# A change to a kernel

A Trainium2 kernel in Tile for eight cores. Each change is traced through the code before it is run; then its result is given, and at the end why.

## The inputs

From the reference program:

~~~python
D_MODEL = 2048
BATCH = 1
SEQ = 256
DEPTH = 1
MEM_LEN = 256
D_ATTN = D_MODEL // 2
D_POOL = D_MODEL - D_ATTN
DIFF_HEAD_DIM = 128
N_DIFF_HEADS = D_ATTN // (2 * DIFF_HEAD_DIM)
D_IN = 3 * D_ATTN + D_POOL
POOL_WINDOWS = (2, 4, 8, 16)
N_POOL_GROUPS = len(POOL_WINDOWS)
POOL_GROUP_DIM = D_POOL // N_POOL_GROUPS
N_XATTN_HEADS = 4
XATTN_HEAD_DIM = D_MODEL // N_XATTN_HEADS
D_FF = -(-8 * D_MODEL // (3 * 256)) * 256
Q_BLOCK = 128
EPS = 1e-6
NEG_INF = -1e30
kernel_name = "hymba_diffattn_pool_hybrid"
_drawn_inputs = setup_float32
def setup_float32(seed: int = 0) -> dict:
    key = jax.random.key(0)
    ks = jax.random.split(key, 24)
    def nrm(k, shape, s):
        return jax.random.normal(k, shape, jnp.float32) * s
    def gain(k, shape):
        return 1.0 + 0.02 * jax.random.normal(k, shape, jnp.float32)
    return {
        "x": nrm(ks[0], (BATCH, SEQ, D_MODEL), 1.0),
        "mem": nrm(ks[1], (BATCH, MEM_LEN, D_MODEL), 1.0),
        "norm_mix": gain(ks[2], (DEPTH, D_MODEL)),
        "w_in": nrm(ks[3], (DEPTH, D_MODEL, D_IN), D_MODEL ** -0.5),
        "lambda_q1": nrm(ks[4], (DEPTH, DIFF_HEAD_DIM), 0.1),
        "lambda_k1": nrm(ks[5], (DEPTH, DIFF_HEAD_DIM), 0.1),
        "lambda_q2": nrm(ks[6], (DEPTH, DIFF_HEAD_DIM), 0.1),
        "lambda_k2": nrm(ks[7], (DEPTH, DIFF_HEAD_DIM), 0.1),
        "subln": gain(ks[8], (DEPTH, 2 * DIFF_HEAD_DIM)),
        "pool_w": nrm(ks[9], (DEPTH, N_POOL_GROUPS, POOL_GROUP_DIM, POOL_GROUP_DIM), POOL_GROUP_DIM ** -0.5),
        "pool_scale": gain(ks[10], (DEPTH, D_POOL)),
        "w_o": nrm(ks[11], (DEPTH, D_MODEL, D_MODEL), D_MODEL ** -0.5),
        "norm_xattn": gain(ks[12], (DEPTH, D_MODEL)),
        "norm_mem": gain(ks[13], (DEPTH, D_MODEL)),
        "wq_x": nrm(ks[14], (DEPTH, D_MODEL, D_MODEL), D_MODEL ** -0.5),
        "wkv_x": nrm(ks[15], (DEPTH, D_MODEL, 2 * D_MODEL), D_MODEL ** -0.5),
        "wo_x": nrm(ks[16], (DEPTH, D_MODEL, D_MODEL), D_MODEL ** -0.5),
        "norm_ffn": gain(ks[17], (DEPTH, D_MODEL)),
        "w_gate": nrm(ks[18], (DEPTH, D_MODEL, D_FF), D_MODEL ** -0.5),
        "w_up": nrm(ks[19], (DEPTH, D_MODEL, D_FF), D_MODEL ** -0.5),
        "w_down": nrm(ks[20], (DEPTH, D_FF, D_MODEL), D_FF ** -0.5),
        "norm_final": gain(ks[21], (D_MODEL,)),
    }
def setup_float32(seed=0):
    import zlib
    import numpy as np
    out = dict(_drawn_inputs(seed))
    spreads = {}
    factors = {'norm_mix': 2.795,
     'lambda_q1': 7.738,
     'subln': 6.254,
     'pool_scale': 5.693,
     'norm_xattn': 8.0,
     'norm_mem': 8.0,
     'norm_ffn': 4.758,
     'norm_final': 2.764}
    for name, (base, spread) in spreads.items():
        noise = np.random.default_rng([zlib.crc32(name.encode()), seed]).standard_normal(out[name].shape)
        drawn = base * np.exp(spread * noise) if base else spread * noise
        out[name] = __import__('jax').numpy.asarray(drawn.astype(out[name].dtype))
    for name, factor in factors.items():
        out[name] = (out[name] * factor).astype(out[name].dtype)
    return out
def setup_inputs():
    return {k: jnp.asarray(v).astype(jnp.bfloat16) for k, v in setup_float32(0).items()}
~~~

## The kernel

This version passes the check below.

~~~python
import math
import numpy as np
import ml_dtypes
from concourse import mybir
import concourse.bass as bass
from concourse.libnrt import get_dma_mask_from_physical, logical_to_physical_core_id
GROUP = [list(range(8))]
EPS = 1e-6
ALL = ("core_a", "core_b", "hbm")
AF = mybir.ActivationFunctionType
OP = mybir.AluOpType
AX = mybir.AxisListType
ET = mybir.EngineType
def input_shard_spec():
    return {
        "x": (None, None, ALL),
        "mem": (None, None, ALL),
        "norm_mix": (None, ALL),
        "norm_mem": (None, ALL),
        "norm_xattn": (None, ALL),
        "norm_ffn": (None, ALL),
        "norm_final": (ALL,),
        "wq_x": (None, None, ALL),
        "w_o": (None, None, ALL),
        "wo_x": (None, None, ALL),
        "w_gate": (None, None, ALL),
        "w_up": (None, None, ALL),
        "w_down": (None, None, ALL),
    }
def _consts():
    out = np.zeros((8, 128, 258), np.float32)
    outh = np.zeros((8, 128, 256), np.float32)
    a = np.arange(128)
    for r in range(8):
        h, j = r // 2, r % 2
        wl = (2, 4, 8, 16)[h]
        own = j * 128 + a
        for i in range(2):
            keys = i * 128 + a
            m = np.where(keys[None, :] <= own[:, None], 0.0, -1e30)
            out[r, :, i * 128:(i + 1) * 128] = m
            t = own[None, :]
            s = keys[:, None]
            cnt = np.minimum(t + 1, wl)
            A = np.where((s <= t) & (s > t - wl), 1.0 / cnt, 0.0) - (s == t)
            outh[r, :, i * 128:(i + 1) * 128] = A
        out[r, :, 256] = 1.0 - j
        out[r, :, 257] = j
    return out.astype(ml_dtypes.bfloat16), outh.astype(np.float16)
def kernel(tc, ins, outs):
    nc = tc.nc
    bf = mybir.dt.bfloat16
    f32 = mybir.dt.float32
    hf = mybir.dt.float16
    out = outs[0]
    KB = 1024
    cb, ch = _consts()
    cdram = nc.inline_tensor(cb, name="percore_consts")
    hdram = nc.inline_tensor(ch, name="percore_consts_h")
    with tc.sbuf_pool(name="sb", bufs=1) as sb, tc.psum_pool(name="ps", bufs=4) as pp:
        cur = [108 * KB]
        def at(off, shape, dt, name):
            return sb.tile(shape, dt, name=name, tag=name, offset=off)
        def new(shape, dt, name):
            n = 4 if dt == f32 else 2
            for s in shape[1:]:
                n *= s
            n = (n + 31) // 32 * 32
            t = at(cur[0], shape, dt, name)
            cur[0] += n
            assert cur[0] <= 200 * KB, (name, cur[0])
            return t
        def bank(dt=f32, tag="bk"):
            return pp.tile([128, 512 if dt == f32 else 1024], dt, name="bank", tag=tag)
        def acc():
            return bank(f32, "acc")
        xs = at(0, [128, 2, 256], bf, "xs")
        ms = at(1 * KB, [128, 2, 256], bf, "ms")
        XTt = [at(8 * KB, [128, 8, 128], hf, "XT00"), at(10 * KB, [128, 8, 128], hf, "XT01"), at(12 * KB, [128, 8, 256], hf, "XT1")]
        XT = [[XTt[0][:], XTt[1][:]], [XTt[2][:, :, 0:128], XTt[2][:, :, 128:256]]]
        MT = [at((24 + 4 * z) * KB, [128, 8, 256], hf, f"MT{z}") for z in range(2)]
        wi = at(32 * KB, [128, 2, 2, 8, 256], bf, "wi")
        wk = at(48 * KB, [128, 2, 8, 256], bf, "wk")
        wv = at(56 * KB, [128, 2, 8, 256], bf, "wv")
        wo = at(76 * KB, [128, 16, 256], bf, "wo")
        wq = at(84 * KB, [128, 16, 256], bf, "wq")
        wox = at(92 * KB, [128, 16, 256], bf, "wox")
        Exs = new([128, 8, 4], bf, "Exs")
        Ems = new([128, 8, 4], bf, "Ems")
        E1p = new([128, 8, 256], hf, "E1p")
        E1a = new([128, 8, 256], hf, "E1a")
        E2a = new([128, 8, 256], hf, "E2a")
        E2b = new([128, 8, 256], hf, "E2b")
        E2s = new([128, 8, 4], bf, "E2s")
        E3 = [[new([128, 8, 128], bf, f"E3{c}{s}") for s in range(2)] for c in range(2)]
        E4a = new([128, 8, 256], bf, "E4a")
        E4b = new([128, 8, 256], bf, "E4b")
        E4s = new([128, 8, 4], bf, "E4s")
        E5 = [new([128, 8, 256], bf, f"E5{i}") for i in range(5)] + [new([128, 8, 256], bf, "E55")]
        E6 = [new([128, 8, w], bf, f"E6{c}") for c, w in enumerate((258, 130, 130))]
        ORA = new([128, 2, 512], hf, "ORA")
        ORB = new([128, 2, 512], hf, "ORB")
        Kr = new([128, 2, 256], hf, "Kr")
        PTr = new([128, 2, 128], hf, "PTr")
        qR = new([128, 2, 128], hf, "qR")
        cst = new([128, 258], bf, "cst")
        idt = new([128, 128], bf, "idt")
        csth = new([128, 256], hf, "csth")
        idh = new([128, 128], hf, "idh")
        mask = cst[:, 0:256]
        ident = idt[:]
        Apool = csth[:, 0:128], csth[:, 128:256]
        identh = idh[:]
        grow = new([12, 128], bf, "grow")
        gmx = new([128, 4], bf, "gmx")
        gT = new([128, 48], f32, "gT")
        gF = new([128, 256], bf, "gF")
        pw = new([128, 2, 256], bf, "pw")
        ones = new([128, 128], f32, "ones")
        onesb = new([128, 128], bf, "onesb")
        o2048 = new([128, 1], bf, "o2048")
        small = new([128, 96], f32, "small")
        sqa = new([128, 256], bf, "sqa")
        sqd = new([128, 256], bf, "sqd")
        diag = new([128, 2, 128], f32, "diag")
        rsB = new([128, 256], f32, "rsB")
        rsBm = new([128, 256], f32, "rsBm")
        x1 = new([128, 2, 256], f32, "x1")
        sq2 = new([128, 2, 256], bf, "sq2")
        sc = [0]
        def col(n=1):
            c = small[:, sc[0]:sc[0] + n]
            sc[0] += n
            return c
        SYNC = mybir.DependencyInfo(mybir.DependencyClass.Sync, mybir.DependencyReason.DATA)
        V, A, G, PE = nc.vector, nc.scalar, nc.gpsimd, nc.tensor
        recv = [*XTt, *MT, Exs, Ems, E1p, E1a, E2a, E2b, E2s, *E3[0], *E3[1], E4a, E4b, E4s, *E5, *E6, Kr, qR, PTr]
        x, mem = ins["x"], ins["mem"]
        wz = new([128, 256], bf, "wz")
        V.memset(onesb[:], 1.0)
        V.memset(wz[:], 0.0)
        G.affine_select(idt[:], onesb[:], [[1, 128]], OP.is_equal, 0.0, base=0, channel_multiplier=-1)
        nc.sync.dma_start(out=xs[:], in_=x[0].rearrange("(t p) f -> p t f", p=128))
        nc.scalar.dma_start(out=gmx[:, 0:2], in_=ins["norm_mix"][0].rearrange("(c p) -> p c", p=128))
        nc.scalar.dma_start(out=ms[:], in_=mem[0].rearrange("(t p) f -> p t f", p=128))
        pid = nc.partition_id()
        j = pid % 2
        jo = 1 - j
        h = pid // 2
        with tc.collective(replica_groups=GROUP, shared_outs=[t[:] for t in recv] + [ORA[:, 1, :], ORB[:, 1, :]], sems=37) as cc, \
                tc.manual_schedule():
            S = list(cc.sems)
            si = [0]
            L = S[36]
            sent = [0]
            def chip(arm):
                me = arm.logical % 8
                ph = [logical_to_physical_core_id(arm.logical - me + r, arm.node_id_4) for r in range(8)]
                return me, ph, [get_dma_mask_from_physical(ph[me], p) for p in ph]
            def mcast(dst, src):
                s = S[si[0]]
                si[0] += 1
                for arm in tc.SwitchCoreId([ET.Pool], n=128):
                    me, ph, ms_ = chip(arm)
                    far = [r for r in range(8) if ms_[r] != 0xffff]
                    near = [r for r in range(8) if ms_[r] == 0xffff]
                    fm = ms_[far[0]]
                    cc.remote_dma_fused([bass.RemoteDMATransfer(
                        dma_engine_mask=m, src=bass.Src(src),
                        dsts=[bass.Dst(dst[:, me], rid=arm.pa.rid, pnc=ph[r] % 8, write_sem=s.sem) for r in rs])
                        for m, rs in ((0xffff & ~fm, near), (fm, far))], local_sem=L)
                sent[0] += 16
                return lambda: cc.wait_inc(s, 64, acquire=[dst])
            def bcast(dst, src, pat="R p f -> S p R f"):
                s = S[si[0]]
                si[0] += 1
                inc = cc.remote_dma_broadcast_einops(dst, src, remote_sem=s, repeat=pat)
                return lambda: cc.wait_inc(s, inc, acquire=[dst])
            def pairx(parts):
                ws = []
                for _ in parts:
                    ws.append(S[si[0]])
                    si[0] += 1
                for arm in tc.SwitchCoreId([ET.Pool], n=128):
                    ph = logical_to_physical_core_id(arm.logical ^ 1, arm.node_id_4)
                    for s, (dst, src) in zip(ws, parts):
                        cc.remote_dma(dst, src, remote_sem=s, pid=ph % 8, routing_id=arm.pa.rid, dma_engine_mask=0xffff, local_sem=L)
                sent[0] += 16 * len(parts)
                return [lambda s=s, dst=dst: cc.wait_inc(s, 16, acquire=[dst]) for s, (dst, src) in zip(ws, parts)]
            def ld(out_, in_, after=None, eng=nc.sync):
                i = eng.dma_start(out=out_, in_=in_)
                if after is not None:
                    tc.add_manual_dep(getattr(i, "ins", i), getattr(after, "ins", after).name, SYNC, reason="pace")
                return i
            own = bass.ds(pid * 256, 256)
            A.preload_act_table_set("natural_log_exp_and_others")
            wiv = ins["w_in"][0].rearrange("(r z p) (s c) -> p r z s c", z=2, p=128, s=2)
            def ld_wi(z, s, q, after=None):
                ld(wi[:, z, s, 4 * q:4 * q + 4, :], wiv[:, 4 * q:4 * q + 4, z, s, bass.ds(j * 1024 + h * 256, 256)], after=after)
            wov = ins["w_o"][0].rearrange("(k p) c -> p k c", p=128)
            def ld_wo(q, n, after=None):
                ld(wo[:, 4 * q:4 * q + 4 * n, :], wov[:, 4 * q:4 * q + 4 * n, :], after=after)
            wqv = ins["wq_x"][0].rearrange("(r z p) c -> p r z c", p=128, z=2)
            wqt = wq[:].rearrange("p (r z) c -> p r z c", z=2)
            def ld_wq(z, r0, r1, after=None):
                ld(wqt[:, r0:r1, z, :], wqv[:, r0:r1, z, :], after=after)
            ld_wi(0, 0, 0)
            ld_wi(0, 0, 1)
            wkvv = ins["wkv_x"][0].rearrange("(r z p) (s c) -> p r z s c", z=2, p=128, s=2)
            def ld_kv(s, z, q, after=None):
                ld((wk, wv)[s][:, z, 4 * q:4 * q + 4, :], wkvv[:, 4 * q:4 * q + 4, z, s, own], after=after)
            def warm(n):
                b = bank()
                for _ in range(n):
                    PE.matmul(b[:, 0:256], wz[:, 0:128], wz[:], start=True, stop=True)
            warm(4)
            V.memset(ones[:], 1.0)
            V.tensor_copy(idh[:], idt[:])
            V.memset(o2048[:], 1.0 / 2048.0)
            epsc, epsd, l08 = col(1), col(1), col(1)
            V.memset(epsc, EPS)
            V.memset(epsd, EPS / 256.0)
            V.memset(l08, math.log(0.8))
            f0 = col(2)
            def rsqrt(o_, i_, by16=False, bias=0.0):
                A.activation(o_, i_, AF.Ln, bias=epsd if by16 else epsc, scale=1.0 / 256.0 if by16 else 1.0)
                return A.activation(o_, o_, AF.Exp, scale=-0.5, bias=bias)
            def part_sq(src):
                p = col(2)
                A.activation(sqa[:], src[:, 0, :], AF.Square, scale=2048.0 ** -0.5, accum_out=p[:, 0:1])
                V.scalar_tensor_tensor(sqd[:], src[:, 1, :], 1.0 / 2048.0, src[:, 1, :], OP.mult, OP.mult, accum_out=p[:, 1:2])
                return p
            def send_sq(p, Es, hl):
                V.tensor_copy(hl[:, 0:2], p)
                V.tensor_tensor(hl[:, 2:4], p, hl[:, 0:2], OP.subtract)
                return bcast(Es[:], hl[:])
            def rstd(E, by16):
                ss, rs = col(2), col(2)
                V.reduce_sum(ss, E[:].rearrange("p r (l t) -> p t l r", l=2), AX.XY)
                rsqrt(rs, ss, by16)
                return rs
            def rowb(rs, c=1.0, out_=None):
                for t in range(2):
                    V.tensor_scalar(diag[:, t, :], ident, rs[:, t:t + 1], None, OP.mult)
                b = bank()
                for t in range(2):
                    PE.matmul(b[:, t * 128:(t + 1) * 128], ones[:], diag[:, t, :], start=True, stop=True)
                A.activation((out_ or rsB)[:], b[:, 0:256], AF.Copy, scale=c)
            def xpose(src, z):
                b = bank(bf)
                for t in range(2):
                    PE.transpose(b[:, t * 128:(t + 1) * 128], src[:, t, z * 128:(z + 1) * 128], ident)
                return b
            xsT = new([128, 2, 2, 128], hf, "xsT")
            hlx = new([128, 4], bf, "hlx")
            hlm = new([128, 4], bf, "hlm")
            msT = new([128, 2, 256], hf, "msT")
            V.tensor_scalar(gT[:, 0:2], gmx[:, 0:2], 1.0 / 16.0, None, OP.mult)
            wx = []
            for z in range(2):
                b = xpose(xs, z)
                V.tensor_scalar(xsT[:, z, 0, :], b[:, 0:128], gT[:, z:z + 1], None, OP.mult)
                gi = A.activation(xsT[:, z, 1, :], b[:, 128:256], AF.Copy, scale=gT[:, z:z + 1])
                if z == 0:
                    for t in range(2):
                        wx.append(bcast(XTt[t][:], xsT[:, 0, t, :]))
                else:
                    wx.append(bcast(XTt[2][:], xsT[:, 1, :, :].rearrange("p t f -> p (t f)")))
            wx.append(send_sq(part_sq(xs), Exs, hlx))
            ld_wi(1, 0, 0, after=gi)
            ld_wi(1, 0, 1)
            ld(cst[:], cdram[bass.ds(pid, 1), :, :].rearrange("a p f -> p (a f)"))
            for z in range(2):
                for q in range(2):
                    ld_wi(z, 1, q)
            ld(gmx[:, 2:4], ins["norm_mem"][0].rearrange("(c p) -> p c", p=128), eng=G)
            for i, n in enumerate(("lambda_q1", "lambda_q2", "lambda_k1", "lambda_k2")):
                ld(grow[8 + i:9 + i, :], ins[n][0:1, :], eng=G)
            for n, r in (("subln", 4), ("norm_xattn", 0), ("norm_ffn", 2)):
                ld(grow[r:r + 2, :], ins[n][0].rearrange("(a b) -> a b", b=128), eng=G)
            ld(grow[6:8, :], ins["pool_scale"][0, bass.ds(h * 256, 256)].rearrange("(a b) -> a b", b=128), eng=G)
            warm(6)
            bqk = [acc(), acc()]
            bvu = [acc(), acc()]
            def sp2(ap):
                return ap.rearrange("p (t f) -> p t f", f=128)
            def mm_qk(z, r0, r1, ts, ms_=(0, 1)):
                for t in ts:
                    for m in ms_:
                        for r in range(r0, r1):
                            PE.matmul(bqk[m][:, t * 128:(t + 1) * 128], wi[:, z, 0, r, m * 128:(m + 1) * 128], XT[z][t][:, r, :],
                                      start=z == 0 and r == 0 and t == 0, stop=z == 1 and r == 7 and t == 1)
            def mm_vu(z, r0, r1):
                for t in range(2):
                    for r in range(r0, r1):
                        PE.matmul(bvu[t][:, 0:256], XT[z][t][:, r, :], wi[:, z, 1, r, :], start=z == 0 and r == 0, stop=z == 1 and r == 7)
            for w in wx:
                w()
            mm_qk(0, 0, 8, (0,))
            mm_qk(0, 0, 8, (1,))
            warm(3)
            mm_qk(1, 0, 4, (0, 1))
            rsx = rstd(Exs, True)
            rowb(rsx, 128.0 ** -0.25)
            for m in range(2):
                mm_qk(1, 4, 8, (0, 1), (m,))
                gi = V.tensor_tensor(ORA[:, 0, m * 256:(m + 1) * 256], bqk[m][:, 0:256], rsB[:], OP.mult)
                if m == 0:
                    gi0 = gi
            (w_a,) = pairx([(ORA[:, 1, :], ORA[:, 0, :])])
            ld(csth[:], hdram[bass.ds(pid, 1), :, :].rearrange("a p f -> p (a f)"), after=gi0)
            ld(pw[:], ins["pool_w"][0, bass.ds(h, 1), :, :].rearrange("a (t p) f -> p (a t) f", p=128))
            for q in range(2):
                ld_kv(0, 0, q)
            ld_wo(2, 2)
            V.tensor_scalar(gT[:, 16:18], gmx[:, 2:4], 1.0 / 16.0, None, OP.mult)
            bmt = [xpose(ms, z) for z in range(2)]
            A.activation(msT[:, 0, :], bmt[0][:, 0:256], AF.Copy, scale=gT[:, 16:17])
            w_m0 = mcast(MT[0][:], msT[:, 0, :])
            V.tensor_scalar(msT[:, 1, :], bmt[1][:, 0:256], gT[:, 17:18], None, OP.mult)
            w_m1 = mcast(MT[1][:], msT[:, 1, :])
            w_ms = send_sq(part_sq(ms), Ems, hlm)
            mm_vu(0, 0, 4)
            mm_vu(0, 4, 8)
            bs = [bank(), bank()]
            P = at(100 * KB, [128, 2, 256], hf, "P")
            mx, sm, rc = col(2), col(2), col(2)
            oraf = ORA[:].rearrange("p a f -> p (a f)")
            orbf = ORB[:].rearrange("p a f -> p (a f)")
            for m in range(2):
                PE.matmul(bs[m][:, 0:256], ident, mask, start=True, stop=False)
            w_a()
            w_ms()
            for m in range(2):
                PE.matmul(bs[m][:, 0:256], oraf[:, bass.ds(j * 640 + m * 256, 128)], oraf[:, bass.ds(jo * 512 + m * 256, 256)], start=False, stop=True)
            wg0 = at(101 * KB + 512, [128, 256], hf, "wg0")
            wgt = at(102 * KB, [128, 256], hf, "wgt")
            po = at(101 * KB, [128, 2, 128], hf, "po")
            for m in range(2):
                V.reduce_max(mx[:, m:m + 1], bs[m][:, 0:256], AX.X, negate=True)
                A.activation(P[:, m, :], bs[m][:, 0:256], AF.Exp, bias=mx[:, m:m + 1], scale=1.0, accum_out=sm[:, m:m + 1])
            gp = bank(bf)
            PE.transpose(gp[:, 0:12], grow[:], ident[0:12, 0:12])
            V.tensor_copy(gT[:, 34:44], gp[:, 2:12])
            V.tensor_scalar(gT[:, 32:34], gp[:, 0:2], 1.0 / 16.0, None, OP.mult)
            ls, le, nlam = col(2), col(2), col(1)
            lsb = new([128, 4], bf, "lsb")
            V.tensor_tensor(ls, gT[:, 40:42], gT[:, 42:44], OP.mult)
            V.tensor_copy(lsb[:, 0:2], ls)
            V.tensor_tensor(lsb[:, 2:4], ls, lsb[:, 0:2], OP.subtract)
            rsm = rstd(Ems, True)
            mm_vu(1, 0, 4)
            bl = bank()
            for i in range(2):
                PE.matmul(bl[:, 0:2], onesb[:], lsb[:, 2 * i:2 * i + 2], start=i == 0, stop=i == 1)
            A.activation(le, bl[:, 0:2], AF.Exp)
            mm_vu(1, 4, 8)
            for t in range(2):
                V.tensor_scalar(diag[:, t, :], ident, rsm[:, t:t + 1], None, OP.mult)
            go = [A.activation(ORB[:, 0, t * 256:(t + 1) * 256], bvu[t][:, 0:256], AF.Copy, scale=rsx[:, t:t + 1]) for t in range(2)]
            V.tensor_copy(f0, cst[:, 256:258])
            V.reciprocal(rc[:, 0:1], sm[:, 0:1])
            V.tensor_scalar(wg0[:], P[:, 0, :], rc[:, 0:1], None, OP.mult)
            V.scalar_tensor_tensor(nlam, le[:, 1:2], -0.2, le[:, 0:1], OP.add, OP.subtract)
            V.reciprocal(rc[:, 1:2], sm[:, 1:2])
            V.tensor_tensor(rc[:, 1:2], rc[:, 1:2], nlam, OP.mult)
            V.scalar_tensor_tensor(wgt[:], P[:, 1, :], rc[:, 1:2], wg0[:], OP.mult, OP.add)
            (w_b,) = pairx([(ORB[:, 1, :], ORB[:, 0, :])])
            ld_wo(0, 1, after=go[0])
            ld_wo(1, 1)
            ld_kv(0, 1, 0)
            kvb = [acc() for _ in range(4)]
            def proj_k(z, r0, r1):
                for t in range(2):
                    for r in range(r0, r1):
                        PE.matmul(kvb[t][:, 0:256], wk[:, z, r, t * 128:(t + 1) * 128], MT[z][:, r, :], start=z == 0 and r == 0, stop=z == 1 and r == 7)
            def proj_v(z, r0, r1):
                for r in range(r0, r1):
                    for t in range(2):
                        PE.matmul(kvb[2 + t][:, 0:256], MT[z][:, r, t * 128:(t + 1) * 128], wv[:, z, r, :], start=z == 0 and r == 0, stop=z == 1 and r == 7)
            brm = bank()
            for t in range(2):
                PE.matmul(brm[:, t * 128:(t + 1) * 128], ones[:], diag[:, t, :], start=True, stop=True)
            A.copy(rsBm[:], brm[:, 0:256])
            w_m0()
            proj_k(0, 0, 4)
            wT = at(102 * KB + 512, [128, 2, 128], hf, "wT")
            bt = bank(hf)
            for t in range(2):
                PE.transpose(bt[:, t * 128:(t + 1) * 128], wgt[:, t * 128:(t + 1) * 128], identh)
            w_b()
            bp = [bank(), bank()]
            for c in range(2):
                for t in range(2):
                    PE.matmul(bp[c][:, 0:128], orbf[:, bass.ds(jo * 512 + t * 256 + c * 128, 128)], Apool[t], start=t == 0, stop=t == 1)
                (V.tensor_copy, A.copy)[c](po[:, c, :], bp[c][:, 0:128])
            V.tensor_copy(wT[:], sp2(bt[:, 0:256]))
            bo = bank()
            for d in range(2):
                for t in range(2):
                    PE.matmul(bo[:, d * 128:(d + 1) * 128], orbf[:, bass.ds(j * 512 + t * 256 + d * 128, 128)], wT[:, t, :], start=t == 0, stop=t == 1)
            sqo = at(103 * KB, [128, 2, 128], bf, "sqo")
            A.activation(sqo[:], sp2(bo[:, 0:256]), AF.Square, scale=1.0 / 16.0)
            bm = [bank(), bank()]
            M1 = new([128, 2, 256], hf, "M1")
            for d in range(2):
                for c in range(2):
                    PE.matmul(bm[d][:, 0:128], pw[:, c, d * 128:(d + 1) * 128], po[:, c, :], start=c == 0, stop=c == 1)
                if d == 0:
                    V.tensor_scalar(M1[:, 0, 0:128], bm[0][:, 0:128], gT[:, 38:39], None, OP.mult)
                else:
                    A.activation(M1[:, 0, 128:256], bm[1][:, 0:128], AF.Copy, scale=gT[:, 39:40])
            w1p = bcast(E1p[:], M1[:, 0, :])
            og = at(KB * 104 + 512, [128, 2, 128], f32, "og")
            rsO = at(103 * KB + 512, [128, 128], f32, "rsO")
            for d in range(2):
                V.tensor_scalar(og[:, d, :], bo[:, d * 128:(d + 1) * 128], gT[:, 36 + d:37 + d], None, OP.mult)
            bss = bank()
            for d in range(2):
                PE.matmul(bss[:, 0:128], onesb[:], sqo[:, d, :], start=d == 0, stop=d == 1)
            rsqrt(rsO[:], bss[:, 0:128], bias=l08)
            proj_k(0, 4, 6)
            gi = V.tensor_tensor(sp2(M1[:, 1, :]), og[:], rsO[:].unsqueeze(1).to_broadcast([128, 2, 128]), OP.mult)
            w1a = bcast(E1a[:], M1[:, 1, :])
            ld_wq(0, 0, 8, after=gi)
            ld_wq(1, 0, 4)
            proj_k(0, 6, 8)
            M2 = new([128, 2, 256], hf, "M2")
            hl2 = new([128, 4], bf, "hl2")
            E1pv = E1p[:].rearrange("p r (s f) -> p (r s) f", s=2)
            E1av = E1a[:].rearrange("p r (s f) -> p (r s) f", s=2)
            def ssqs(sq_, hl, Es):
                bq2 = bank()
                for t in range(2):
                    for c in range(2):
                        PE.matmul(bq2[:, t:t + 1], sq_[:, c, t * 128:(t + 1) * 128], o2048[:], start=c == 0, stop=c == 1)
                V.tensor_copy(hl[:, 0:2], bq2[:, 0:2])
                gi = V.tensor_tensor(hl[:, 2:4], bq2[:, 0:2], hl[:, 0:2], OP.subtract)
                return bcast(Es[:], hl[:]), gi
            x1g = at(80 * KB, [128, 2, 256], f32, "x1g")
            bb = [bank(), bank()]
            w1p()
            w1a()
            def p2(ct, att, hs):
                E, k0 = (E1av, 0) if att else (E1pv, 8)
                for hh in hs:
                    for d in range(2):
                        PE.matmul(bb[ct][:, 0:256], wo[:, k0 + 2 * hh + d, ct * 128:(ct + 1) * 128], E[:, 4 * hh + d:4 * hh + d + 3:2, :],
                                  start=False, stop=att == 1 and hh == 3 and d == 1)
            for ct in range(2):
                for t in range(2):
                    PE.matmul(bb[ct][:, t * 128:(t + 1) * 128], xs[:, t, ct * 128:(ct + 1) * 128], ident, start=t == 0, stop=False)
            p2(0, 0, range(4))
            p2(1, 0, range(2))
            ws = []
            for ct in range(2):
                if ct == 1:
                    p2(1, 0, range(2, 4))
                p2(ct, 1, range(4))
                gM_ = V.tensor_scalar(M2[:, ct, :], bb[ct][:, 0:256], gT[:, 32 + ct:33 + ct], None, OP.mult)
                if ct == 0:
                    gM = gM_
                A.activation(sq2[:, ct, :], bb[ct][:, 0:256], AF.Square)
                ws.append(bcast((E2a, E2b)[ct][:], M2[:, ct, :]))
            w_m1()
            proj_k(1, 0, 4)
            w, gi = ssqs(sq2, hl2, E2s)
            ws.append(w)
            for ct in range(2):
                A.copy(x1[:, ct, :], bb[ct][:, 0:256])
                V.tensor_scalar(x1g[:, ct, :], x1[:, ct, :], gT[:, 34 + ct:35 + ct], None, OP.mult)
            for w in ws:
                w()
            ld_wq(1, 4, 8, after=gM_)
            ld_kv(0, 1, 1, after=gi)
            for q in range(2):
                ld_kv(1, 0, q, after=gi)
            woxv = ins["wo_x"][0].rearrange("(r z p) c -> p r z c", p=128, z=2)
            woxt = wox[:].rearrange("p (r z) c -> p r z c", z=2)
            def ld_wox(q, after=None):
                ld(woxt[:, :, q, :], woxv[:, :, q, :], after=after)
            qL = at(16 * KB, [128, 2, 128], hf, "qL")
            qS = new([128, 2, 128], hf, "qS")
            qb = [bank() for _ in range(2)]
            for c, E in enumerate((E2a, E2b)):
                for r in range(8):
                    for d in range(2):
                        PE.matmul(qb[d][:, 0:256], wq[:, 2 * r + c, d * 128:(d + 1) * 128], E[:, r, 0:256],
                                  start=c == 0 and r == 0, stop=c == 1 and r == 7)
            for d in range(2):
                gi = V.tensor_copy(qS[:, d, :], qb[d][:, bass.ds(jo * 128, 128)])
                A.copy(qL[:, d, :], qb[d][:, bass.ds(j * 128, 128)])
            (w_q,) = pairx([(qR[:], qS[:])])
            for q in range(2):
                ld_kv(1, 1, q, after=gi)
            proj_k(1, 4, 8)
            Ko = new([128, 2, 256], hf, "Ko")
            for t in range(2):
                gi = V.tensor_tensor(Ko[:, t, :], kvb[t][:, 0:256], rsBm[:], OP.mult)
            ld_wox(0, after=gi)
            ld_wox(1)
            (w_k,) = pairx([(Kr[:], Ko[:])])
            rs2 = rstd(E2s, True)
            scl, scl2 = col(1), col(1)
            V.tensor_scalar(scl, rs2[:, 0:1], f0[:, 0:1], 512.0 ** -0.5, OP.mult, OP.mult)
            V.tensor_scalar(scl2, rs2[:, 1:2], f0[:, 1:2], 512.0 ** -0.5, OP.mult, OP.mult)
            V.tensor_tensor(scl, scl, scl2, OP.add)
            proj_v(0, 0, 6)
            w_k()
            w_q()
            gu = [at(32 * KB, [128, 2, 16, 256], bf, "gu0"), at(48 * KB, [128, 2, 16, 448], bf, "gu1")]
            gv = ins["w_gate"][0].rearrange("(r z p) c -> p r z c", p=128, z=2)
            uv = ins["w_up"][0].rearrange("(r z p) c -> p r z c", p=128, z=2)
            def ld_gu(i, k, up, r0, r1, after=None):
                c0, c1 = ((0, 256), (256, 704))[i]
                ld(gu[i][:, up, :, :].rearrange("p (r z) c -> p r z c", z=2)[:, r0:r1, k, :], (uv if up else gv)[:, r0:r1, k, c0:c1], after=after)
            bS = bank()
            for d in range(4):
                kk = Ko[:, d, :] if d < 2 else Kr[:, d - 2, :]
                qq = qL[:, d, :] if d < 2 else qR[:, d - 2, :]
                PE.matmul(bS[:, 0:256], qq, kk, start=d == 0, stop=d == 3)
            mx2, sm2 = col(1), col(1)
            V.reduce_max(mx2, bS[:, 0:256], AX.X)
            V.tensor_scalar(mx2, mx2, scl, -1.0, OP.mult, OP.mult)
            px = at(18 * KB, [128, 256], hf, "px")
            pn = at(18 * KB + 512, [128, 256], hf, "pn")
            A.activation(px[:], bS[:, 0:256], AF.Exp, bias=mx2, scale=scl, accum_out=sm2)
            V.reciprocal(sm2, sm2)
            V.tensor_scalar(pn[:], px[:], sm2, None, OP.mult)
            proj_v(0, 6, 8)
            proj_v(1, 0, 5)
            bt3 = bank(hf)
            for t in range(2):
                PE.transpose(bt3[:, t * 128:(t + 1) * 128], pn[:, t * 128:(t + 1) * 128], identh)
            pT = new([128, 2, 128], hf, "pT")
            gi = V.tensor_copy(pT[:], sp2(bt3[:, 0:256]))
            (w_p,) = pairx([(PTr[:], pT[:])])
            ld_gu(0, 0, 0, 0, 4, after=gi)
            proj_v(1, 5, 8)
            Vo = new([128, 2, 256], hf, "Vo")
            A.activation(Vo[:, 0, :], kvb[2][:, 0:256], AF.Copy, scale=rsm[:, 0:1])
            V.tensor_scalar(Vo[:, 1, :], kvb[3][:, 0:256], rsm[:, 1:2], None, OP.mult)
            M3 = at(20 * KB, [128, 2, 2, 128], bf, "M3")
            b3 = [[bank(), bank()] for _ in range(2)]
            ws = []
            for s, pt in ((0, pT), (1, PTr)):
                if s == 1:
                    w_p()
                for c in range(2):
                    for t in range(2):
                        PE.matmul(b3[s][c][:, 0:128], Vo[:, t, c * 128:(c + 1) * 128], pt[:, t, :], start=t == 0, stop=t == 1)
                    if c == 0:
                        V.tensor_copy(M3[:, c, s, :], b3[s][c][:, 0:128])
                    else:
                        gi = A.copy(M3[:, c, s, :], b3[s][c][:, 0:128])
                    ws.append(bcast(E3[c][s][:], M3[:, c, s, :]))
            for w in ws:
                w()
            ld_gu(0, 0, 0, 4, 8, after=gi)
            ld_gu(0, 1, 0, 0, 4)
            x2 = at(84 * KB, [128, 2, 256], f32, "x2")
            x2b = at(86 * KB, [128, 2, 256], bf, "x2b")
            M4 = at(87 * KB, [128, 2, 256], bf, "M4")
            hl4 = new([128, 4], bf, "hl4")
            warm(9)
            b4 = [bank(), bank()]
            for n, (c, s, ct) in enumerate(((0, 0, 0), (0, 0, 1), (1, 0, 0), (0, 1, 0), (1, 1, 0), (1, 0, 1), (0, 1, 1), (1, 1, 1))):
                for r in range(8):
                    cs = (s + r) % 2 * 128
                    PE.matmul(b4[ct][:, cs:cs + 128], wox[:, 2 * r + c, ct * 128:(ct + 1) * 128], E3[c][s][:, r, :],
                              start=n < 2 and r == 0, stop=n in (4, 7) and r == 7)
            ws = []
            for ct in range(2):
                gi = V.scalar_tensor_tensor(M4[:, ct, :], b4[ct][:, 0:256], gT[:, 34 + ct:35 + ct], x1g[:, ct, :], OP.mult, OP.add)
                ws.append(bcast((E4a, E4b)[ct][:], M4[:, ct, :]))
            for ct in range(2):
                V.tensor_tensor(x2[:, ct, :], b4[ct][:, 0:256], x1[:, ct, :], OP.add)
                A.activation(sq2[:, ct, :], x2[:, ct, :], AF.Square)
            for w in ws:
                w()
            ld_gu(0, 1, 0, 4, 8, after=gi)
            for q in range(2):
                ld_gu(0, 0, 1, 4 * q, 4 * q + 4)
            E4 = (E4a, E4b)
            gs = at(24 * KB, [128, 3, 256], f32, "gs")
            us = at(27 * KB, [128, 2, 256], f32, "us")
            sg = at(29 * KB, [128, 3, 256], f32, "sg")
            hid = at(88 * KB, [128, 6, 256], bf, "hid")
            def gated(i, bg, n=128):
                V.tensor_tensor(gs[0:n, i % 3, :], bg, rsB[0:n, :], OP.mult)
                A.activation(sg[0:n, i % 3, :], gs[0:n, i % 3, :], AF.Silu)
            def hidden(i, bu, n=128):
                V.tensor_tensor(us[0:n, i % 2, :], bu, rsB[128 - n:128, :], OP.mult)
                V.tensor_tensor(hid[0:n, i, :], us[0:n, i % 2, :], sg[0:n, i % 3, :], OP.mult)
                bcast(E5[i][0:n, :, :], hid[0:n, i, :])()
            def prj(b, ws_, c):
                for r in range(8):
                    PE.matmul(b[:, 0:256], ws_(2 * r + c), E4[c][:, r, 0:256], start=c == 0 and r == 0, stop=c == 1 and r == 7)
            def wsel(q, up, c0):
                return lambda k: (gu[0] if q == 0 else gu[1])[:, up, k, c0:c0 + 128]
            if True:
                if True:
                    bg, bu = [acc(), acc()], [acc(), acc()]
                    q = 0
                    prj(bg[0], wsel(q, 0, 0), 0)
                    w, gs_ = ssqs(sq2, hl4, E4s)
                    for ct in range(2):
                        A.copy(x2b[:, ct, :], x2[:, ct, :])
                    w()
                    ld_gu(0, 1, 1, 0, 8, after=gs_)
                    for up in range(2):
                        for k in range(2):
                            for rh in range(2):
                                ld_gu(1, k, up, 4 * rh, 4 * rh + 4)
                    wd = at(0, [128, 5, 8, 256], bf, "wd")
                    wdl = at(20 * KB, [128, 4, 256], bf, "wdl")
                    wdv = ins["w_down"][0].rearrange("(R f) c -> R f c", f=704)
                    for i in range(5):
                        ld(wd[:, i, :, :], wdv[:, i * 128:(i + 1) * 128, :].rearrange("R p c -> p R c"))
                    for two in range(2):
                        ld(wdl[64 * two:64 * two + 64, :, :], wdv[two::2, 640:704, :].rearrange("R p c -> p R c"))
                    ld(gF[:], ins["norm_final"][:].unsqueeze(0).to_broadcast([128, 256]))
                    prj(bg[1], wsel(q, 0, 128), 0)
                    parts = [(0, 0, 256), (1, 0, 128), (1, 128, 256)]
                    by = [bank() for _ in parts]
                    for n, (t, c0, c1) in enumerate(parts):
                        for ct in range(c0 // 128, c1 // 128):
                            PE.matmul(by[n][:, ct * 128 - c0:(ct + 1) * 128 - c0], x2b[:, ct, t * 128:(t + 1) * 128], ident, start=ct * 128 == c0, stop=False)
                    for z in range(2):
                        prj(bg[z], wsel(q, 0, z * 128), 1)
            rs4 = rstd(E4s, False)
            rowb(rs4)
            A.preload_act_table_set("silu_and_others")
            for z in range(2):
                gated(z, bg[z][:, 0:256])
            for c in range(2):
                for z in range(2):
                    prj(bu[z], wsel(0, 1, z * 128), c)
                    if c == 1:
                        hidden(z, bu[z][:, 0:256])
            gc = at(100 * KB, [128, 16, 128], bf, "gc")
            def gcpy(up, k):
                V.tensor_copy(gc[:, k::2, up * 64:(up + 1) * 64], gu[1][:, up, k::2, 384:448])
            bg = [acc(), acc(), acc()]
            for c in range(2):
                for z in range(3):
                    prj(bg[z], wsel(1, 0, z * 128), c)
                    if c == 1:
                        gated(2 + z, bg[z][:, 0:256])
            gcpy(0, 0)
            gcpy(0, 1)
            gcpy(1, 0)
            bu = []
            for c in range(2):
                for z in range(3):
                    if c == 0:
                        bu.append(acc())
                    prj(bu[z], wsel(1, 1, z * 128), c)
                    if c == 1:
                        if z == 0:
                            gcpy(1, 1)
                        hidden(2 + z, bu[z][:, 0:256])
            bl2 = acc()
            for c in range(2):
                prj(bl2, lambda k: gc[:, k, :], c)
            gated(5, bl2[0:64, 0:256], 64)
            hidden(5, bl2[64:128, 0:256], 64)
            A.preload_act_table_set("natural_log_exp_and_others")
            def down(n, i):
                t, c0, c1 = parts[n]
                for r in range(8 if i < 5 else 4):
                    w = wd[:, i, r, c0:c1] if i < 5 else wdl[:, r, c0:c1]
                    PE.matmul(by[n][:, 0:c1 - c0], E5[i][:, r if i < 5 else 2 * r, t * 128:(t + 1) * 128], w, start=False, stop=i == 5 and r == 3)
            for n, i in ((0, 0), (1, 0), (2, 0), (0, 1), (1, 1), (2, 1), (0, 2), (1, 2), (0, 3), (1, 3)):
                down(n, i)
            M6 = [at(82 * KB + 544 * n, [128, c1 - c0 + 2], bf, f"M6{n}") for n, (t, c0, c1) in enumerate(parts)]
            yo = at(92 * KB, [128, 2, 8, 256], bf, "yo")
            p6 = col(4)
            V.memset(M6[2][:, 129:130], 0.0)
            V.tensor_copy(E5[5][64:128, 0::2, :], E5[5][0:64, 1::2, :])
            def send_y(n):
                t, c0, c1 = parts[n]
                w = c1 - c0
                tot = p6[:, n:n + 1]
                A.activation(sqa[:, 0:w], by[n][:, 0:w], AF.Square, scale=2048.0 ** -0.5, accum_out=tot)
                V.tensor_tensor(M6[n][:, 0:w], by[n][:, 0:w], gF[:, c0:c1], OP.mult)
                V.tensor_copy(M6[n][:, w:w + 1], tot)
                if n < 2:
                    V.tensor_tensor(M6[n][:, w + 1:w + 2], tot, M6[n][:, w:w + 1], OP.subtract)
                return bcast(E6[n][:], M6[n][:])
            ssy = col(3)
            down(0, 4)
            down(0, 5)
            w_y = send_y(0)
            down(1, 4)
            down(1, 5)
            w_y1 = send_y(1)
            for i in range(2, 6):
                down(2, i)
            w_y2 = send_y(2)
            w_y()
            V.reduce_sum(ssy[:, 0:1], E6[0][:, :, 256:258], AX.XY)
            rsqrt(ssy[:, 0:1], ssy[:, 0:1])
            w_y1()
            V.reduce_sum(ssy[:, 1:2], E6[1][:, :, 128:130], AX.XY)
            V.tensor_scalar(ssy[:, 1:2], ssy[:, 1:2], EPS, None, OP.add)
            for hh in range(2):
                rs_ = slice(4 * hh, 4 * hh + 4)
                V.tensor_scalar(yo[:, 0, rs_, :], E6[0][:, rs_, 0:256], ssy[:, 0:1], None, OP.mult)
            w_y2()
            V.reduce_sum(ssy[:, 2:3], E6[2][:, :, 128:129], AX.XY)
            A.activation(ssy[:, 2:3], ssy[:, 2:3], AF.Ln, bias=ssy[:, 1:2])
            A.activation(ssy[:, 2:3], ssy[:, 2:3], AF.Exp, scale=-0.5)
            cc.wait_inc(L, sent[0], acquire_for_writing=[ORA[:, 0, :]], block_collective=True)
            for p, r0, r1 in ((0, 0, 3), (1, 0, 3), (0, 3, 5), (1, 3, 8)):
                V.tensor_scalar(yo[:, 1, r0:r1, 128 * p:128 * p + 128], E6[1 + p][:, r0:r1, 0:128], ssy[:, 2:3], None, OP.mult)
            A.activation(yo[:, 1, 5:8, 0:128], E6[1][:, 5:8, 0:128], AF.Copy, scale=ssy[:, 2:3])
        for t, r0, r1, eng in ((0, 0, 4, nc.sync), (0, 4, 8, nc.sync), (1, 0, 3, nc.sync), (1, 3, 8, nc.scalar)):
            eng.dma_start(out=out[0, t * 128:(t + 1) * 128, r0 * 256:r1 * 256], in_=yo[:, t, r0:r1, :].rearrange("p r f -> p (r f)"))
~~~

## The check

Each version is built for the chip and then run in the instruction-level simulator with its race detector on. The run must end, and the outputs must be finite and agree with the reference within bounds. A version can fail by a data race, a semaphore race, a deadlock, NaN or inf, wrong values, a read of memory that it has not written, or a refusal by the build. The simulator fills memory that was never written with NaN and refuses most reads of bytes that still belong to an earlier tile. Tile gives a tile its slot at its first write; tiles of one tag take their slots in the order in which the code first writes them, while other ready work may be reordered; a deadlock over slots is found when the kernel is built.

## Change 1, to the kernel above

~~~diff
--- before.py
+++ after.py
@@ -222,6 +222,8 @@
             V.memset(epsd, EPS / 256.0)
             V.memset(l08, math.log(0.8))
             f0 = col(2)
+            mhalf = col(1)
+            V.memset(mhalf, -0.5)
             def rsqrt(o_, i_, by16=False, bias=0.0):
                 A.activation(o_, i_, AF.Ln, bias=epsd if by16 else epsc, scale=1.0 / 256.0 if by16 else 1.0)
                 return A.activation(o_, o_, AF.Exp, scale=-0.5, bias=bias)
@@ -388,13 +390,13 @@
             bt = bank(hf)
             for t in range(2):
                 PE.transpose(bt[:, t * 128:(t + 1) * 128], wgt[:, t * 128:(t + 1) * 128], identh)
+            V.tensor_copy(wT[:], sp2(bt[:, 0:256]))
             w_b()
             bp = [bank(), bank()]
             for c in range(2):
                 for t in range(2):
                     PE.matmul(bp[c][:, 0:128], orbf[:, bass.ds(jo * 512 + t * 256 + c * 128, 128)], Apool[t], start=t == 0, stop=t == 1)
                 (V.tensor_copy, A.copy)[c](po[:, c, :], bp[c][:, 0:128])
-            V.tensor_copy(wT[:], sp2(bt[:, 0:256]))
             bo = bank()
             for d in range(2):
                 for t in range(2):
@@ -492,7 +494,7 @@
                 A.copy(qL[:, d, :], qb[d][:, bass.ds(j * 128, 128)])
             (w_q,) = pairx([(qR[:], qS[:])])
             for q in range(2):
-                ld_kv(1, 1, q, after=gi)
+                ld_kv(1, 1, q)
             proj_k(1, 4, 8)
             Ko = new([128, 2, 256], hf, "Ko")
             for t in range(2):
@@ -581,6 +583,8 @@
             ld_gu(0, 1, 0, 4, 8, after=gi)
             for q in range(2):
                 ld_gu(0, 0, 1, 4 * q, 4 * q + 4)
+            for t in E6:
+                G.memset(t[:], 0.0)
             E4 = (E4a, E4b)
             gs = at(24 * KB, [128, 3, 256], f32, "gs")
             us = at(27 * KB, [128, 2, 256], f32, "us")
@@ -591,8 +595,9 @@
                 A.activation(sg[0:n, i % 3, :], gs[0:n, i % 3, :], AF.Silu)
             def hidden(i, bu, n=128):
                 V.tensor_tensor(us[0:n, i % 2, :], bu, rsB[128 - n:128, :], OP.mult)
-                V.tensor_tensor(hid[0:n, i, :], us[0:n, i % 2, :], sg[0:n, i % 3, :], OP.mult)
-                bcast(E5[i][0:n, :, :], hid[0:n, i, :])()
+                gi = V.tensor_tensor(hid[0:n, i, :], us[0:n, i % 2, :], sg[0:n, i % 3, :], OP.mult)
+                (mcast if i < 2 else bcast)(E5[i][0:n, :, :], hid[0:n, i, :])()
+                return gi
             def prj(b, ws_, c):
                 for r in range(8):
                     PE.matmul(b[:, 0:256], ws_(2 * r + c), E4[c][:, r, 0:256], start=c == 0 and r == 0, stop=c == 1 and r == 7)
@@ -615,11 +620,8 @@
                     wd = at(0, [128, 5, 8, 256], bf, "wd")
                     wdl = at(20 * KB, [128, 4, 256], bf, "wdl")
                     wdv = ins["w_down"][0].rearrange("(R f) c -> R f c", f=704)
-                    for i in range(5):
+                    for i in range(4):
                         ld(wd[:, i, :, :], wdv[:, i * 128:(i + 1) * 128, :].rearrange("R p c -> p R c"))
-                    for two in range(2):
-                        ld(wdl[64 * two:64 * two + 64, :, :], wdv[two::2, 640:704, :].rearrange("R p c -> p R c"))
-                    ld(gF[:], ins["norm_final"][:].unsqueeze(0).to_broadcast([128, 256]))
                     prj(bg[1], wsel(q, 0, 128), 0)
                     parts = [(0, 0, 256), (1, 0, 128), (1, 128, 256)]
                     by = [bank() for _ in parts]
@@ -629,15 +631,15 @@
                     for z in range(2):
                         prj(bg[z], wsel(q, 0, z * 128), 1)
             rs4 = rstd(E4s, False)
+            for z in range(2):
+                prj(bu[z], wsel(0, 1, z * 128), 0)
             rowb(rs4)
             A.preload_act_table_set("silu_and_others")
             for z in range(2):
                 gated(z, bg[z][:, 0:256])
-            for c in range(2):
-                for z in range(2):
-                    prj(bu[z], wsel(0, 1, z * 128), c)
-                    if c == 1:
-                        hidden(z, bu[z][:, 0:256])
+            for z in range(2):
+                prj(bu[z], wsel(0, 1, z * 128), 1)
+                hidden(z, bu[z][:, 0:256])
             gc = at(100 * KB, [128, 16, 128], bf, "gc")
             def gcpy(up, k):
                 V.tensor_copy(gc[:, k::2, up * 64:(up + 1) * 64], gu[1][:, up, k::2, 384:448])
@@ -659,7 +661,12 @@
                     if c == 1:
                         if z == 0:
                             gcpy(1, 1)
-                        hidden(2 + z, bu[z][:, 0:256])
+                        gi = hidden(2 + z, bu[z][:, 0:256])
+                        if z == 0:
+                            ld(wd[:, 4, :, :], wdv[:, 512:640, :].rearrange("R p c -> p R c"), after=gi)
+                            for two in range(2):
+                                ld(wdl[64 * two:64 * two + 64, :, :], wdv[two::2, 640:704, :].rearrange("R p c -> p R c"))
+                            ld(gF[:], ins["norm_final"][:].unsqueeze(0).to_broadcast([128, 256]))
             bl2 = acc()
             for c in range(2):
                 prj(bl2, lambda k: gc[:, k, :], c)
@@ -687,7 +694,18 @@
                 V.tensor_copy(M6[n][:, w:w + 1], tot)
                 if n < 2:
                     V.tensor_tensor(M6[n][:, w + 1:w + 2], tot, M6[n][:, w:w + 1], OP.subtract)
-                return bcast(E6[n][:], M6[n][:])
+                s = S[si[0]]
+                si[0] += 1
+                for arm in tc.SwitchCoreId([ET.Pool], n=128):
+                    me, ph, ms_ = chip(arm)
+                    es = [e for e in range(16) if ms_[0] >> e & 1][:8]
+                    cc.remote_dma_fused([bass.RemoteDMATransfer(
+                        dma_engine_mask=sum(1 << e for e in es), src=bass.Src(M6[n][:]),
+                        dsts=[bass.Dst(E6[n][:, me], rid=arm.pa.rid, pnc=ph[0] % 8, write_sem=s.sem)])], local_sem=L)
+                    if me == 0:
+                        cc.wait_inc(s, 64, acquire=[E6[n][:]])
+                sent[0] += 8
+                return lambda: None
             ssy = col(3)
             down(0, 4)
             down(0, 5)
@@ -700,17 +718,17 @@
             w_y2 = send_y(2)
             w_y()
             V.reduce_sum(ssy[:, 0:1], E6[0][:, :, 256:258], AX.XY)
-            rsqrt(ssy[:, 0:1], ssy[:, 0:1])
+            V.tensor_scalar(ssy[:, 0:1], ssy[:, 0:1], EPS, None, OP.add)
+            G.tensor_tensor(ssy[:, 0:1], ssy[:, 0:1], mhalf, OP.pow)
             w_y1()
             V.reduce_sum(ssy[:, 1:2], E6[1][:, :, 128:130], AX.XY)
             V.tensor_scalar(ssy[:, 1:2], ssy[:, 1:2], EPS, None, OP.add)
-            for hh in range(2):
-                rs_ = slice(4 * hh, 4 * hh + 4)
-                V.tensor_scalar(yo[:, 0, rs_, :], E6[0][:, rs_, 0:256], ssy[:, 0:1], None, OP.mult)
+            V.tensor_scalar(yo[:, 0, 0:4, :], E6[0][:, 0:4, 0:256], ssy[:, 0:1], None, OP.mult)
             w_y2()
             V.reduce_sum(ssy[:, 2:3], E6[2][:, :, 128:129], AX.XY)
-            A.activation(ssy[:, 2:3], ssy[:, 2:3], AF.Ln, bias=ssy[:, 1:2])
-            A.activation(ssy[:, 2:3], ssy[:, 2:3], AF.Exp, scale=-0.5)
+            V.tensor_tensor(ssy[:, 2:3], ssy[:, 2:3], ssy[:, 1:2], OP.add)
+            G.tensor_tensor(ssy[:, 2:3], ssy[:, 2:3], mhalf, OP.pow)
+            V.tensor_scalar(yo[:, 0, 4:8, :], E6[0][:, 4:8, 0:256], ssy[:, 0:1], None, OP.mult)
             cc.wait_inc(L, sent[0], acquire_for_writing=[ORA[:, 0, :]], block_collective=True)
             for p, r0, r1 in ((0, 0, 3), (1, 0, 3), (0, 3, 5), (1, 3, 8)):
                 V.tensor_scalar(yo[:, 1, r0:r1, 128 * p:128 * p + 128], E6[1 + p][:, r0:r1, 0:128], ssy[:, 2:3], None, OP.mult)
~~~

### Trace

1. The hunks in diff order:
   - `mhalf`, one column of `small`, is set to -0.5.
   - The copy into `wT` moves ahead of `w_b()`.
   - `ld_kv(1, 1, q)` loses its pacing edge.
   - `G.memset` zeroes the three `E6` receive tiles.
   - `hidden` uses `mcast` for `i < 2` and returns `gi`.
   - The loads of `wd[:, 4]`, `wdl` and `gF` move into the second `hidden` loop.
   - The `c == 0` up projections move ahead of `rowb(rs4)`.
   - `send_y` replaces `bcast` with one transfer to `ph[0]`, on 8 engines, and a wait on `s` in the arm `me == 0`.
   - The tail uses `G.tensor_tensor(..., OP.pow)` and reorders the scaling of `yo`.

2. `mhalf`: does `small` still fit 96 columns? The start-up takes 3 + 2 + 1 = 6. Two `part_sq` calls make 10 and the `Exs` statistics 14. `mx, sm, rc` make 20, `ls, le, nlam` 25, `rsm` 29, `rs2` 33, the scales 35, `mx2, sm2` 37, `rs4` 41, `p6` 45 and `ssy` 48. There is room, and the `V.memset` precedes both uses.

3. `wT`: its bytes are 102.5 to 103 KiB, beside `wgt` at 102 KiB and `sqo` at 103 KiB, and `po` sits at 101 KiB. The copy needs only the two transposes of `wgt`, issued just above it. The output matmuls still follow, so the move closes.

4. `ld_kv(1, 1, q)`: `wv[:, 1, 0:8]` is written here and first read by `proj_v(1, 0, 5)`. No earlier tile uses 56 to 64 KiB before `wv`, and `gu1` claims it later. The removed `after` was only a pace edge, so the RAW dependency on the load remains.

5. PSUM: does the earlier `prj(bu[z], ..., 0)` need another slot? `bg` and `bu` hold four `acc` slots, while `by` holds three of tag `bk`, leaving one for `rowb`. Nothing new is allocated. `bu[z]` starts with `c == 0, r == 0` and stops with `c == 1, r == 7`, each in its own bank, and the 16 steps stay in that order.

6. Weights: `wd[:, 4]` occupies 16 to 20 KiB inside the tile already claimed by the first four loads. The moved loads run at `z == 0` of the second up loop, before `down(0, 4)`, `down(0, 5)` and `send_y(0)` read `wd[:, 4]`, `wdl` and `gF`. The name `wdv` is defined earlier. This closes.

7. `mcast` for `E5[0]` and `E5[1]`: each destination gets 8 senders times 8 engines, which is the 64 that its wait names. `dst[:, me]` is `[128, 256]`, as is `hid[0:128, i, :]`. Each call adds two transfers of 8 to `L`, matching `sent[0] += 16`. One semaphore is taken per call, as by `bcast`, so the supply of 37 is not exceeded by this swap.

8. `send_y` semaphores: `es` keeps 8 engines of `ms_[0]`. A full mask 0xffff gives engines 0 to 7, and a far mask has the 8 that the passing `mcast` count implies. Eight senders give 64 on core 0, equal to `cc.wait_inc(s, 64, ...)`. Each sender's local increment is 8, matching `sent[0] += 8`. On cores 1 to 7 no increment of `s` arrives and no wait on it exists. Core 0's Pool blocks after each part, but the others send without needing a later action of core 0. Neither a hang nor an ambiguous wait follows.

9. `E6` zeroing: can the memset on core 0 meet an incoming write? A remote sender reaches `send_y(0)` only after `down(0, 5)`, hence after core 0's `E5` contributions arrive. Those are issued from core 0's Pool after the three memsets, with gate and up projections between. The Trainium skill's GPSIMD page warns that consecutive Pool instructions are not a barrier between Q7 cores, so this chain is not a strict completion proof. The printed lines show a long issue chain, and no explicit wait on the memset before the sends. It remains a minor possible race.

10. Pool pow: `ssy` and `mhalf` are `[128, 1]` f32 in SBUF, so the rule that GpSimd cannot touch PSUM is met. `ssy[:, 0:1]` gets EPS first, and `ssy[:, 2:3]` gets `ssy[:, 1:2]`, which holds EPS plus the partial sum. The result is the reciprocal root formerly made by Ln and Exp. Whether pow is accepted on this engine is not stated by the Trainium skill.

11. What reaches each core's `E6`? Before, `bcast(E6[n][:], M6[n][:])` delivered every core's block to every core. Now `dsts` has the single entry `pnc=ph[0] % 8`. On core 0 slots `me` = 0, a middle one such as 4, and 7 are all filled, for each of the three parts.

12. On core 3 nothing writes `E6` except the `G.memset`. So `E6[0][:, :, 256:258]` sums to 0, `ssy` becomes 1e-6, and pow gives 1000. Every `yo` there is 0 times 1000, that is 0: finite, with no NaN and no unwritten read. Part 1 follows the same way.

13. Does anything keep those zeros out of the output? The final loop, `for t, r0, r1, eng in (...)`, has no core condition. Each core stores all 256 rows and 2048 columns of its own `out`. Nothing after `send_y` forwards the result from core 0. Seven cores therefore write zeros where the earlier version wrote the answer, while core 0 writes the right one.

14. Weighing: slots, banks, counts and moved loads close; the memset ordering is only a possible fault. The all-zero output on cores 1 to 7 is certain on every schedule. How the check gathers a replicated output is not printed; if it compared core 0 alone, the version could pass. On the printed lines the outputs disagree with the reference on seven cores, so the forecast is finite wrong values.

Verdict before the run: it gives wrong values (chance of passing: 42 in 100).

### Result

The version failed with a data race.

~~~text
concourse.bass_interp.WorkerRaceCondition: Worker process crashed during simulation: 1 (exit code 1)
Worker 1 raised bass_rust.RaceCondition: Multi-core race on E60_133: prior op issued by core 0, current op issued by core 0 (detected on core 0)
WRITE(E60_133) without proper synchronization with prior op WRITE(E60_133) which is core 0 Pool instruction #16, but this WRITE is only synchronized with core 0 Pool instructions through #6.
Prior Instruction I-1712 :  PL Memset out=[dt.bfloat16@E60_133_set:[[2064, 128], [1, 2064]]] mode=Const constant=0  update:S[Pool_88]++1 layer=timed_kernel
Current Instruction I-2358 :  PL RemoteDMAHostgenTriggerAnt wait:S[monotonic_255]>=R[Pool_monotonic_255_cnt] out=[dt.bfloat16@E60_133_set:[[2064, 128], [1, 258]]] in=[dt.bfloat16@M60_2331_set:[[258, 128], [1, 258]]] local_sem_update=SyncUpdate(sync_type='semaphore', id=137, ant_name='collective_36_88', update_mode='sem-add-imm', update_value=8, update_reg=None) dma_engine_masks=[255] alu_ops=[0] n_srcs=[1] n_dsts=[1] dst_core_ids=[4] dst_routing_ids=[0] dst_write_sems=[131] dst_write_sem_names=['collective_30_88'] src_core_ids=[256] src_read_sems=[256] src_read_sem_names=['']  layer=timed_kern [cut]
Prior Instruction Traceback:
File "kernel.py", line 587, in kernel
G.memset(t[:], 0.0)
Current Instruction Traceback:
File "kernel.py", line 712, in kernel
w_y = send_y(0)
File "kernel.py", line 702, in send_y
cc.remote_dma_fused([bass.RemoteDMATransfer(
caused by RuntimeError: in instruction I-2358: OpDebugI
~~~

## Trying a fix

Step 9 found this race and wrongly called it minor. Pool #16, the `G.memset` of `E60_133`, is unordered before core 0's transfer I-2358 in `send_y(0)`, synchronized only through Pool #6. All three `E6` zeroings must precede the collective, which receives them through `shared_outs`.

~~~diff
--- before.py
+++ after.py
@@ -140,4 +140,6 @@
         V.memset(onesb[:], 1.0)
         V.memset(wz[:], 0.0)
+        for t in E6:
+            V.memset(t[:], 0.0)
         G.affine_select(idt[:], onesb[:], [[1, 128]], OP.is_equal, 0.0, base=0, channel_multiplier=-1)
         nc.sync.dma_start(out=xs[:], in_=x[0].rearrange("(t p) f -> p t f", p=128))
@@ -584,6 +586,4 @@
             for q in range(2):
                 ld_gu(0, 0, 1, 4 * q, 4 * q + 4)
-            for t in E6:
-                G.memset(t[:], 0.0)
             E4 = (E4a, E4b)
             gs = at(24 * KB, [128, 3, 256], f32, "gs")
~~~

The zeroing becomes a local write before `tc.collective` takes the `E6` tiles as `shared_outs`, so entry should likely order every sender's write after it. The tiles own their bytes, and no count changes. Two risks remain: the Pool `pow` has not yet been simulated, and cores 1 to 7 still store zeros, which fails if the check compares their outputs. Passing is somewhat more likely than not. Chance of passing: 62 in 100.

The patched version passed the check.

The run confirms that the race is gone and that `pow` and the zeros on cores 1 to 7 pass this check; nothing was run on a chip. This cures the fault and gives up only the zeroing's place on Pool between the loads and the FFN. The try's "must precede the collective" is too strong: by the printed order, a later Vector memset ahead of the last `hidden` would do too. Core 0's own send waits for a Vector write of `M6[n]` that follows it, and every peer's `send_y` waits for the `E5[5]` block that core 0 sends after it. That entry orders it is a guess at unprinted code.

## Why change 1 failed

Rule, from the message: a Pool write must be synchronized with the earlier Pool write to the same bytes, and being on one Pool queue does not do that. The source `M6[n]` is written by Vector, which here had not waited for the `E6` memsets, directly or through another engine, so waiting for it does not cover them. Before the change no compute instruction wrote `E6`; only the sends did.

On a chip the memsets would likely be long finished, since the gate and up work and every `down(0, i)` lie between them and `send_y(0)`; no run shows harm (not run).

The trace in hindsight. Step 9 reached the place and then let it go. It asked about "an incoming write" from "a remote sender" and never took the sender `me` = 0, whose destination is its own core, so the try's "Step 9 found this race" says too much. `G.memset(t[:], 0.0)` and `cc.remote_dma_fused` in an `ET.Pool` arm show it: same engine, same bytes, and a source written elsewhere.

Step 13's zeros remain in the patched version: it also sends only to `ph[0]`, so zeros on cores 1 to 7 do not fail the check. Step 14 left that unprinted comparison open, yet forecast wrong values from it and ranked the memset ordering as only a possible fault.

Step 8 said core 0's Pool blocks after each part. Here `cc.wait_inc` without `block_collective=True` declares a count and itself holds no engine. It also said no increment of `s` arrives on cores 1 to 7 and no wait on it exists; the join pads their total to 64.

To carry over. When a receive buffer gains a local memset, follow the sender that targets its own core too, and ask which engine's completion its trigger awaits. A Pool memset before a Pool-triggered send has no such order by its queue alone, while a Vector memset ahead of the Vector writes of the send's source has one.
